# Two transformer layers: gated-linear and dilated attention, memory cross-attention, convolutional gated FFN

A Trainium2 kernel in raw Bass, and a series of changes to it. Each change is traced through the code, then its result is given.

The kernel runs as a series of phases, most of them an `ExitStack` that takes its own SBUF tensors and semaphores, opens one `nc.Block()` with a program for each engine it uses, and closes with semaphore clears and an all-engine barrier. Inside a phase the engines are ordered only by counted semaphores: each DMA load adds 16, and a compute step that signals adds 1. Matrix products of float32 data are mostly split into a high and a low float32r part and accumulated in PSUM as three products. In `ffn_phase` the 22 column chunks of each half are handled in 11 groups of two: up-projections fill PSUM banks 0 to 3, a three-tap convolution and a Silu gate follow on the scalar and vector engines, and down-projections pass through banks 4 to 7 and are added into `X`. `project_phase`, `attention_phase`, `gla_phase`, `merge_phase` and `out_phase` use the same pattern for the mixers.

## The inputs

The reference program's inputs, by name, type and shape:

~~~text
x: float32 [1, 1024, 1024]
mem: float32 [1, 256, 1024]
positions: int32 [1, 1024]
mem_norm: float32 [1024]
mix_norm: float32 [2, 1024]
xa_w_kv: float32 [2, 1024, 512]
xa_q_norm: float32 [2, 64]
xa_k_norm: float32 [2, 64]
ffn_norm: float32 [2, 1024]
ffn_w_up: float32 [2, 1024, 5632]
ffn_conv_w: float32 [2, 3, 5632]
ffn_conv_b: float32 [2, 5632]
ffn_w_down: float32 [2, 2816, 1024]
a_w_in: float32 [1024, 2576]
a_w_gate2: float32 [16, 384]
a_b_gate: float32 [384]
a_o_norm: float32 [192]
a_w_out: float32 [1024, 1024]
b_w_in: float32 [1024, 4864]
b_q_norm: float32 [128]
b_k_norm: float32 [128]
b_w_out: float32 [768, 1024]
c_w_in: float32 [1024, 2316]
c_conv_w: float32 [4, 1280]
c_conv_b: float32 [1280]
c_dt_bias: float32 [12]
c_a_log: float32 [12]
c_d: float32 [12]
c_norm: float32 [768]
c_w_out: float32 [1024, 1024]
d_w_in: float32 [1024, 3328]
d_lower_bounds: float32 [2, 768]
d_o_norm: float32 [128]
d_w_out: float32 [1024, 1024]
~~~

## The kernel

This version passes the check below. Parts that the changes do not touch are left out, as marked.

~~~python
import concourse.bass as bass
from concourse import mybir
from concourse.alu_op_type import AluOpType as ALU
import math
from contextlib import ExitStack
F32 = mybir.dt.float32
F32R = mybir.dt.float32r
ACT = mybir.ActivationFunctionType
AX = mybir.AxisListType
P = 128
D = 1024
SEQ = 1024
DC = D // P
TT = SEQ // P
HALF = 512
FF = 2816
FC = FF // P
GROUPS = FC // 2
BANKS = 8
def phase_semaphore(nc, ctx, name):
    s = ctx.enter_context(nc.semaphore(name))
    ctx.callback(nc.gpsimd.sem_clear, s)
    return s
def split_matmul(nc, out, lhs_hi, lhs_lo, rhs_hi, rhs_lo, start, stop):
    nc.tensor.matmul(out, lhs_hi, rhs_hi, start=start, stop=False)
    nc.tensor.matmul(out, lhs_hi, rhs_lo, start=False, stop=False)
    return nc.tensor.matmul(out, lhs_lo, rhs_hi, start=False, stop=stop)
def ffn_phase(nc, ph, psum, ident, X, hT_hi, hT_lo, w_up, conv_w, conv_b, w_down, x_out):
    with ExitStack() as ctx:
        ctx.callback(nc.all_engine_barrier)
        def sb(name, shape, dt=F32):
            return ctx.enter_context(nc.sbuf_tensor(f"{ph}_{name}", shape, dt))
        def sem(name):
            return phase_semaphore(nc, ctx, f"{ph}_{name}")
# ... lines 35 to 42 left out
        conv_out = [sb("conv_gate", [P, SEQ]), sb("conv_value", [P, SEQ])]
        taps_rows = sb("taps_rows", [2 * FC, 4, P])
        taps = sb("taps", [P, 4, 2 * FC])
        up_loaded = [sem("up_loaded_gate"), sem("up_loaded_value")]
        down_loaded = sem("down_loaded")
        taps_loaded = sem("taps_loaded")
        taps_turned = sem("taps_turned")
        taps_ready = sem("taps_ready")
        up_high = sem("up_high")
        up_split = sem("up_split")
# ... lines 53 to 68 left out
        def over_groups(eng, group):
            group(0, 0)
            group(1, 1)
            with eng.Fori(0, (GROUPS - 3) // 2) as it:
                group(it * 2 + 2, 0)
                group(it * 2 + 3, 1)
            group(GROUPS - 1, 0, last=True)
        def is_first(g):
            return isinstance(g, int) and g == 0
        block = ctx.enter_context(nc.Block())
        @block.sync
        def _(sp):
            for k in range(3):
                sp.dma_start(taps_rows[:, k, :], conv_w[k, :].rearrange("(c p) -> c p", p=P)).then_inc(taps_loaded, 16)
            sp.dma_start(taps_rows[:, 3, :], conv_b.rearrange("(c p) -> c p", p=P)).then_inc(taps_loaded, 16)
            def group(g, par, last=False):
                for c in range(2):
                    for j in range(2):
                        n = g * 4 + 2 * c + j
                        if not is_first(g) or c:
                            sp.wait_ge(up_split, n - 1)
                        sp.dma_start(up_raw[j][:, :, :],
                                     up_view[:, :, bass.ds(g * 2 * P + (j * FC + c) * P, P)]).then_inc(up_loaded[j], 16)
                if not is_first(g):
                    sp.wait_ge(down_split, g)
                sp.dma_start(down_raw[:, :, :], down_view[:, bass.ds(g * 2, 2), :]).then_inc(down_loaded, 16)
            over_groups(sp, group)
            for t in range(TT):
                sp.wait_ge(x_added, 2 * TT * (GROUPS - 1) + 2 * t + 2)
                sp.dma_start(x_out[t * P:(t + 1) * P, :], X[:, t, :]).then_inc(stored, 16)
            sp.wait_ge(stored, 16 * TT)
        @block.scalar
        def _(act):
            def high_up(n_slot, n):
                act.wait_ge(up_loaded[n_slot], n * 8 + (16 - 8 * n_slot))
                nc.scalar.activation(up_hi[n_slot][:, :, :], up_raw[n_slot][:, :, :], ACT.Copy).then_inc(up_high, 1)
            def high_down(g):
                act.wait_ge(down_loaded, g * 16 + 16)
                if not is_first(g):
                    act.wait_ge(down_done, g * (2 * TT))
                nc.scalar.activation(down_hi[:, :, :], down_raw[:, :, :], ACT.Copy).then_inc(down_high, 1)
            high_up(0, 0)
            high_up(1, 1)
            act.wait_ge(taps_ready, 1)
            def group(g, par, last=False):
                if not is_first(g):
                    high_down(g - 1)
                for c in range(2):
                    for j in range(2):
                        n = g * 4 + 2 * c + j
                        act.wait_ge(up_done, n + 1)
                        if not (last and c):
                            high_up(j, n + 2)
                        if not is_first(g) or c:
                            act.wait_ge(act_split, g * 2 + c)
                        f = g * 2 + (c + j * FC)
                        nc.scalar.activation(conv_out[j][:, :], ups[j], ACT.Identity,
                                             bias=taps[:, 3, bass.ds(f, 1)], scale=taps[:, 2, bass.ds(f, 1)]
                                             ).then_inc(conv_started, 1)
                        if j == 1:
                            act.wait_ge(conv_done, n)
                            nc.scalar.activation(conv_out[0][:, :], conv_out[0][:, :], ACT.Silu).then_inc(gate_done, 1)
                            act.wait_ge(prod_done, g * 2 + (c + 1))
                            if not is_first(g) and not (isinstance(g, int) and g == 1):
                                act.wait_ge(down_done, g * (2 * TT) - 2 * TT)
                            nc.scalar.activation(act_hi[par][:, c, :], conv_out[0][:, :], ACT.Copy).then_inc(act_high, 1)
            over_groups(act, group)
            high_down(GROUPS - 1)
        @block.vector
        def _(dve):
            dve.wait_ge(taps_turned, 1)
            nc.vector.tensor_copy(taps[:, :, :], psum[:, 4, 0:8 * FC].rearrange("p (k f) -> p k f", k=4)).then_inc(taps_ready, 1)
            def low_up(n_slot, n):
                dve.wait_ge(up_high, n + 1)
                nc.vector.tensor_tensor(up_lo[n_slot][:, :, :], up_raw[n_slot][:, :, :],
                                        up_hi[n_slot][:, :, :].bitcast(F32), ALU.subtract).then_inc(up_split, 1)
            def low_down(g):
                dve.wait_ge(down_high, g + 1)
                nc.vector.tensor_tensor(down_lo[:, :, :], down_raw[:, :, :], down_hi[:, :, :].bitcast(F32),
                                        ALU.subtract).then_inc(down_split, 1)
            def add_group(g, banks):
                for i in banks:
                    dve.wait_ge(down_done, g * (2 * TT) + i + 1)
                    xs = X[:, i // 2, (i % 2) * HALF:(i % 2 + 1) * HALF]
                    nc.vector.tensor_tensor(xs, xs, psum[:, 4 + i % 4, :], ALU.add).then_inc(x_added, 1)
            low_up(0, 0)
            low_up(1, 1)
            dve.wait_ge(taps_ready, 1)
            def group(g, par, last=False):
                if not is_first(g):
                    low_down(g - 1)
                for c in range(2):
                    for j in range(2):
                        n = g * 4 + 2 * c + j
                        if not (last and c):
                            low_up(j, n + 2)
                        f = g * 2 + (c + j * FC)
                        y = conv_out[j]
                        dve.wait_ge(conv_started, n + 1)
                        nc.vector.scalar_tensor_tensor(y[:, 1:SEQ], ups[j][:, 0:SEQ - 1], taps[:, 1, bass.ds(f, 1)],
                                                       y[:, 1:SEQ], ALU.mult, ALU.add).then_inc(conv_tap, 1)
                        dve.wait_ge(conv_tap, n + 1)
                        nc.vector.scalar_tensor_tensor(y[:, 2:SEQ], ups[j][:, 0:SEQ - 2], taps[:, 0, bass.ds(f, 1)],
                                                       y[:, 2:SEQ], ALU.mult, ALU.add).then_inc(conv_done, 1)
                    if c and not is_first(g):
                        add_group(g - 1, range(0, 4))
                    dve.wait_ge(conv_done, g * 4 + 2 * c + 2)
                    dve.wait_ge(gate_done, g * 2 + (c + 1))
                    nc.vector.tensor_tensor(conv_out[0][:, :], conv_out[0][:, :], conv_out[1][:, :],
                                            ALU.mult).then_inc(prod_done, 1)
                    if c and not is_first(g):
                        add_group(g - 1, range(4, 8))
                    dve.wait_ge(prod_done, g * 2 + (c + 1))
                    dve.wait_ge(act_high, g * 2 + (c + 1))
                    nc.vector.tensor_tensor(act_lo[par][:, c, :], conv_out[0][:, :],
                                            act_hi[par][:, c, :].bitcast(F32), ALU.subtract).then_inc(act_split, 1)
                if not is_first(g):
                    add_group(g - 1, range(8, 2 * TT))
            over_groups(dve, group)
            low_down(GROUPS - 1)
            add_group(GROUPS - 1, range(2 * TT))
        @block.tensor
        def _(pe):
            pe.wait_ge(taps_loaded, 64)
            for k in range(4):
                turn = nc.tensor.transpose(psum[:, 4, k * 2 * FC:(k + 1) * 2 * FC], taps_rows[:, k, :],
                                           ident[0:2 * FC, 0:2 * FC])
            turn.then_inc(taps_turned, 1)
            pe.wait_ge(taps_ready, 1)
            def down_group(g, par):
                pe.wait_ge(act_split, g * 2 + 2)
                pe.wait_ge(down_split, g + 1)
                for i in range(2 * TT):
                    t, half = i // 2, i % 2
                    if not is_first(g) or i >= 4:
                        pe.wait_ge(x_added, g * (2 * TT) + (i - 3))
                    for c in range(2):
                        tok = slice(t * P, (t + 1) * P)
# ... lines 207 to 210 left out
            def group(g, par, last=False):
                for c in range(2):
                    for j in range(2):
                        n = g * 4 + 2 * c + j
                        pe.wait_ge(up_split, n + 1)
                        if not is_first(g) or c:
                            pe.wait_ge(conv_done, n - 1)
                        for d in range(DC):
                            for w, h, first, final in ((up_hi, hT_hi, d == 0, False), (up_hi, hT_lo, False, False),
                                                       (up_lo, hT_hi, False, d == DC - 1)):
                                for half in range(2):
                                    mm = nc.tensor.matmul(psum[:, 2 * j + half, :], w[j][:, d, :],
                                                          h[:, d, half * HALF:(half + 1) * HALF],
                                                          start=first, stop=final)
                        mm.then_inc(up_done, 1)
                if not is_first(g):
                    down_group(g - 1, 1 - par)
            over_groups(pe, group)
            down_group(GROUPS - 1, (GROUPS - 1) % 2)
EPS = 1e-6
N_MEM = 256
XA_HEADS, XA_DIM = 4, 64
D_XA = XA_HEADS * XA_DIM
D_MIX = 768
GLA_HEADS, GLA_DK, GLA_DV, GLA_RANK = 4, 96, 192, 16
CHUNK = 64
DIL_DIM, DIL_HEADS = 128, 4
D_DIL = DIL_DIM * DIL_HEADS
DILATIONS = (1, 4, 16)
NEG = -1e30
class Norm:
    def __init__(self, nc, ctx, ph, psum, bank0, ident, gain_t, neg_half, out_hi, out_lo):
        self.nc, self.psum, self.bank0, self.ident = nc, psum, bank0, ident
        self.gain_t, self.neg_half, self.hi, self.lo = gain_t, neg_half, out_hi, out_lo
        def sb(name, shape):
            return ctx.enter_context(nc.sbuf_tensor(f"{ph}_{name}", shape, F32))
        def sem(name):
            return phase_semaphore(nc, ctx, f"{ph}_{name}")
# ... lines 249 to 260 left out
    def act_scale(self, act, t, rows):
        nc, buf = self.nc, self.scaled_rows[t % 2]
        if t >= 2:
            act.wait_ge(self.turned, t - 1)
        nc.scalar.activation(buf[:, :], rows, ACT.Square, accum_out=self.sums[:, t:t + 1]).then_inc(self.squared, 1)
        act.wait_ge(self.rstd_ready, t + 1)
        nc.scalar.activation(buf[:, :], rows, ACT.Copy, scale=self.rstd[:, t:t + 1]).then_inc(self.scaled, 1)
# ... lines 268 to 273 left out
    def pe(self, pe, t):
# ... lines 275 to 277 left out
        for d in range(DC):
            turn = self.nc.tensor.transpose(self.psum[:, self.bank0 + 2 * (t % 2) + d // 4, (d % 4) * P:(d % 4 + 1) * P],
                                            self.scaled_rows[t % 2][:, d * P:(d + 1) * P], self.ident[:, :])
        turn.then_inc(self.turned, 1)
    def dve_gain(self, dve, t):
        dve.wait_ge(self.turned, t + 1)
# ... lines 284 to 296 left out
def norm_phase(nc, ph, psum, ident, neg_half, rows_dram, tiles, gain, out_hi, out_lo):
    with ExitStack() as ctx:
        ctx.callback(nc.all_engine_barrier)
        rows = [ctx.enter_context(nc.sbuf_tensor(f"{ph}_rows{i}", [P, D], F32)) for i in range(2)]
        gain_t = ctx.enter_context(nc.sbuf_tensor(f"{ph}_gain", [P, DC], F32))
        loaded = [phase_semaphore(nc, ctx, f"{ph}_loaded{i}") for i in range(2)]
        gain_loaded = phase_semaphore(nc, ctx, f"{ph}_gain_loaded")
# ... lines 304 to 306 left out
        def _(sp):
            for t in range(tiles):
                if t >= 2:
                    sp.wait_ge(norm.scaled, t - 1)
                sp.dma_start(rows[t % 2][:, :], rows_dram[t * P:(t + 1) * P, :]).then_inc(loaded[t % 2], 16)
        @block.scalar
        def _(act):
            act.dma_start(gain_t[:, :], gain.rearrange("(d p) -> p d", p=P), allow_slow_non_contiguous=True).then_inc(gain_loaded, 16)
            for t in range(tiles):
                act.wait_ge(loaded[t % 2], 16 * (t // 2 + 1))
                norm.act_scale(act, t, rows[t % 2][:, :])
                if t >= 1:
                    norm.act_high(act, t - 1)
            norm.act_high(act, tiles - 1)
        @block.gpsimd
        def _(pool):
            for t in range(tiles):
                norm.pool(pool, t)
        @block.tensor
        def _(pe):
            for t in range(tiles):
                norm.pe(pe, t)
        @block.vector
        def _(dve):
            dve.wait_ge(gain_loaded, 16)
            for t in range(tiles):
                norm.dve_gain(dve, t)
                norm.dve_low(dve, t)
def out_phase(nc, ph, psum, ident, neg_half, XY, chunks, w_out, x_dram, gain, out_hi, out_lo):
    with ExitStack() as ctx:
        ctx.callback(nc.all_engine_barrier)
        def sb(name, shape, dt=F32):
            return ctx.enter_context(nc.sbuf_tensor(f"{ph}_{name}", shape, dt))
        def sem(name):
            return phase_semaphore(nc, ctx, f"{ph}_{name}")
# ... lines 342 to 359 left out
        def _(sp):
            for k in range(chunks):
                if k >= 2:
                    sp.wait_ge(w_split, k - 1)
                sp.dma_start(w_raw[k % 2][:, :], w_out[k * P:(k + 1) * P, :]).then_inc(w_loaded[k % 2], 16)
            for t in range(TT):
                if t >= 1:
                    sp.wait_ge(x_ready, 2 * t)
                sp.dma_start(x_old[:, :], x_dram[t * P:(t + 1) * P, :]).then_inc(x_loaded, 16)
# ... lines 369 to 372 left out
        def _(act):
            act.dma_start(gain_t[:, :], gain.rearrange("(d p) -> p d", p=P), allow_slow_non_contiguous=True).then_inc(gain_loaded, 16)
            def y_part(t):
                act.wait_ge(y_turned, t + 1)
                if t >= 1:
                    act.wait_ge(summed, 2 * t)
                nc.scalar.activation(y_hi[:, :, :], y_cols(t), ACT.Copy).then_inc(y_high, 1)
            for k in range(chunks):
                act.wait_ge(w_loaded[k % 2], 16 * (k // 2 + 1))
                nc.scalar.activation(w_hi[:, k, :], w_raw[k % 2][:, :], ACT.Copy).then_inc(w_high, 1)
                if k == 0:
                    y_part(0)
            for t in range(TT):
                if t + 1 < TT:
                    y_part(t + 1)
                act.wait_ge(x_ready, 2 * t + 2)
                norm.act_scale(act, t, XY[:, t, :])
                if t >= 1:
                    norm.act_high(act, t - 1)
            norm.act_high(act, TT - 1)
        @block.gpsimd
        def _(pool):
            for t in range(TT):
                norm.pool(pool, t)
        @block.vector
        def _(dve):
# ... lines 399 to 419 left out
            norm.dve_low(dve, TT - 1)
        @block.tensor
        def _(pe):
            def y_turn(t):
                if t >= 2:
                    pe.wait_ge(x_ready, 2 * t - 2)
                for k in range(chunks):
                    turn = nc.tensor.transpose(psum[:, 2 * (t % 2) + k // 4, (k % 4) * P:(k % 4 + 1) * P],
                                               XY[:, t, k * P:(k + 1) * P], ident[:, :])
                turn.then_inc(y_turned, 1)
            y_turn(0)
            for t in range(TT):
                if t + 1 < TT:
                    y_turn(t + 1)
                pe.wait_ge(y_split, t + 1)
                for half in range(2):
                    cols = slice(half * HALF, (half + 1) * HALF)
                    for k in range(chunks):
                        if t == 0 and half == 0:
                            pe.wait_ge(w_split, k + 1)
                        last = split_matmul(nc, psum[:, 2 * (t % 2) + half, :], y_hi[:, k, :], y_lo[:, k, :],
                                            w_hi[:, k, cols], w_lo[:, k, cols], k == 0, k == chunks - 1)
                    last.then_inc(summed, 1)
                if t >= 1:
                    norm.pe(pe, t - 1)
            norm.pe(pe, TT - 1)
def project_phase(nc, ph, psum, ident, neg_half, tiles, stat_hi, stat_lo, blocks, extra_loads=()):
# ... lines 447 to 463 left out
    gates_before, n = [], 0
    for b in blocks:
        gates_before.append(n)
        n += tiles * (b["kind"] == "gate")
    with ExitStack() as ctx:
        ctx.callback(nc.all_engine_barrier)
        def sb(name, shape, dt=F32):
            return ctx.enter_context(nc.sbuf_tensor(f"{ph}_{name}", shape, dt))
        def sem(name):
            return phase_semaphore(nc, ctx, f"{ph}_{name}")
        width = max(b["w"].shape[1] for b in blocks)
        w_raw = [sb(f"w_raw{i}", [P, half_d, width]) for i in range(2)]
        w_hi = [sb(f"w_hi{i}", [P, half_d, width], F32R) for i in range(2)]
        w_lo = [sb(f"w_lo{i}", [P, half_d, width], F32R) for i in range(2)]
        w_loaded = [sem(f"w_loaded{i}") for i in range(2)]
        extra_loaded = sem("extra_loaded")
        w_high, w_split = sem("w_high"), sem("w_split")
        first_read = sem("first_read")
        done = sem("done")
        gate_free = sem("gate_gained")
        if n_heads:
            hw = max(b["w"].shape[1] for b in blocks if b["kind"] == "heads")
            squares = sb("squares", [P, 2, hw])
            sums = sb("head_sums", [P, 2, 4])
            rstd = sb("head_rstd", [P, 2, 4])
            rows = sb("head_rows", [P, hw])
            roped = [sb(f"head_roped{i}", [P, hw]) for i in range(3)]
            cross = sb("rope_cross", [P, hw])
        squared, mean, rstd_ready = sem("squared"), sem("mean"), sem("rstd_ready")
        rows_ready, link = sem("rows_ready"), sem("rope_link")
        turned, turn_out = sem("turned"), sem("turn_out")
        free = {"act": sem("freed_by_act"), "dve": rows_ready}
        def bank_of(T):
            b, t = divmod(T, tiles)
            g = t // 3
            return 3 * ((b * n_groups + g) % 2) + t % 3
        block = ctx.enter_context(nc.Block())
        @block.sync
        def _(sp):
            for out, src in extra_loads:
                sp.dma_start(out, src).then_inc(extra_loaded, 16)
            for s in range(2 * len(blocks)):
                b, kh = divmod(s, 2)
                w = blocks[b]["w"]
                if s >= 2:
                    sp.wait_ge(w_split, s - 1)
                sp.dma_start(w_raw[kh][:, :, 0:w.shape[1]],
                             w.rearrange("(d p) n -> p d n", p=P)[:, kh * half_d:(kh + 1) * half_d, :]).then_inc(w_loaded[kh], 16)
        def slots_free(eng, s):
            b, kh = divmod(s, 2)
            if b >= 1:
                if kh == 0:
                    eng.wait_ge(first_read, b)
                else:
                    eng.wait_ge(done, tiles * b)
        def over_tiles(split, tile, turn):
            split(0)
            split(1)
            before = []
            for b in range(len(blocks)):
                for g, group in enumerate(groups):
                    if g == n_groups - 1 and b + 1 < len(blocks):
                        split(2 * b + 2)
                    for t in group:
                        tile(b, t)
                    if g == n_groups - 1 and b + 1 < len(blocks):
                        split(2 * b + 3)
                    for bt in before:
                        turn(*bt)
                    before = [(b, t) for t in group]
            for bt in before:
                turn(*bt)
        @block.scalar
        def _(act):
# ... lines 538 to 545 left out
            def tile(b, t):
                blk, T = blocks[b], b * tiles + t
                n = blk["w"].shape[1]
                acc = psum[:, bank_of(T), 0:n]
                act.wait_ge(done, T + 1)
                if blk["kind"] == "heads":
                    H, dim = heads_before[T], blk["dim"]
                    if H >= 2:
                        act.wait_ge(rows_ready, H - 1)
                    for h in range(n // dim):
                        nc.scalar.activation(squares[:, H % 2, h * dim:(h + 1) * dim], acc[:, h * dim:(h + 1) * dim], ACT.Square,
                                             accum_out=sums[:, H % 2, h:h + 1]).then_inc(squared, 1)
                else:
                    nc.scalar.activation(blk["dest"](t), acc, ACT.Silu if blk["kind"] == "gate" else ACT.Copy).then_inc(free["act"], 1)
            def turn(b, t):
                blk, T = blocks[b], b * tiles + t
                if blk["kind"] != "heads":
                    return
                H, n = heads_before[T], blk["w"].shape[1]
                act.wait_ge(turned, H + 1)
                for i, (dst, src) in enumerate(blk["dest"](t, psum[:, 6 + H % 2, 0:n])):
                    ins = nc.scalar.activation(dst, src, ACT.Copy)
                ins.then_inc(turn_out, 1)
            over_tiles(split, tile, turn)
        @block.gpsimd
        def _(pool):
            n_sq = 0
            for b, blk in enumerate(blocks):
                if blk["kind"] != "heads":
                    continue
                for t in range(tiles):
                    H, nh, dim = heads_before[b * tiles + t], blk["w"].shape[1] // blk["dim"], blk["dim"]
                    n_sq += nh
                    s, r = sums[:, H % 2, 0:nh], rstd[:, H % 2, 0:nh]
                    pool.wait_ge(squared, n_sq)
                    if H >= 2:
                        pool.wait_ge(rows_ready, H - 1)
                    nc.gpsimd.tensor_scalar(s, s, 1.0 / dim, EPS, ALU.mult, ALU.add).then_inc(mean, 1)
                    pool.wait_ge(mean, H + 1)
                    nc.gpsimd.tensor_tensor(r, s, neg_half[:, 0:nh], ALU.pow).then_inc(rstd_ready, 1)
        @block.vector
        def _(dve):
# ... lines 588 to 596 left out
            def tile(b, t):
                blk, T = blocks[b], b * tiles + t
                n = blk["w"].shape[1]
                acc = psum[:, bank_of(T), 0:n]
                if blk["kind"] == "gate":
                    dve.wait_ge(free["act"], freed[T][1])
# ... lines 603 to 605 left out
                if blk["kind"] != "heads":
                    return
                H, dim = heads_before[T], blk["dim"]
                nh, buf = n // dim, rows if blk.get("rope") else roped[H % 3]
                dve.wait_ge(rstd_ready, H + 1)
                if H >= 3:
# ... lines 612 to 635 left out
            over_tiles(split, tile, lambda b, t: None)
        @block.tensor
        def _(pe):
            before = []
            def turns():
                for b, t in before:
# ... lines 642 to 648 left out
                    for i in range(n // P):
                        ins = nc.tensor.transpose(psum[:, 6 + H % 2, i * P:(i + 1) * P],
                                                  roped[H % 3][:, i * P:(i + 1) * P], ident[:, :])
                    ins.then_inc(turned, 1)
            for b, blk in enumerate(blocks):
                n = blk["w"].shape[1]
                for g, group in enumerate(groups):
                    G = b * n_groups + g
# ... lines 657 to 662 left out
                    for kh in range(2):
                        pe.wait_ge(w_split, 2 * b + kh + 1)
                        for t in group:
# ... lines 666 to 670 left out
                            if kh == 1:
                                last.then_inc(done, 1)
                        if kh == 0 and g == n_groups - 1:
                            last.then_inc(first_read, 1)
                    turns()
                    before[:] = [(b, t) for t in group]
            turns()
def attention_phase(nc, ph, psum, ident, scale, units, stage_tile=None, lse=None):
    U = len(units)
    with ExitStack() as ctx:
        ctx.callback(nc.all_engine_barrier)
        def sb(name, shape, dt=F32):
            return ctx.enter_context(nc.sbuf_tensor(f"{ph}_{name}", shape, dt))
        def sem(name):
            return phase_semaphore(nc, ctx, f"{ph}_{name}")
        S, T, O = 3, 2, 2
        masked = [sb(f"masked{i}", [P, 2 * P]) for i in range(3)]
        probs = [sb(f"probs{i}", [P, 2 * P]) for i in range(3)]
        probs_t = [sb(f"probs_t{i}", [P, 2 * P]) for i in range(3)]
        top = sb("top", [P, U])
# ... lines 691 to 703 left out
        logged, lse_done = sem("logged"), sem("lse_done")
        block = ctx.enter_context(nc.Block())
        T_LAG, O_LAG = 2, 3
        @block.tensor
        def _(pe):
            for i in range(U + O_LAG):
                if i < U:
                    q, k, n, mask, vals, out = units[i]
                    if i >= S:
                        pe.wait_ge(topped, i - S + 1)
                    nc.tensor.matmul(psum[:, i % S, 0:n], q, k, start=True, stop=True).then_inc(scored, 1)
                u = i - T_LAG
                if 0 <= u < U:
# ... lines 717 to 720 left out
                    for c in range(n // P):
                        ins = nc.tensor.transpose(psum[:, S + u % T, c * P:(c + 1) * P], probs[u % 3][:, c * P:(c + 1) * P], ident[:, :])
                    ins.then_inc(turned, 1)
                u = i - O_LAG
                if 0 <= u < U:
# ... lines 726 to 729 left out
                    for c, v in enumerate(vals):
                        ins = nc.tensor.matmul(psum[:, S + T + u % O, 0:v.shape[-1]], probs_t[u % 3][:, c * P:(c + 1) * P], v,
                                               start=c == 0, stop=c == len(vals) - 1)
                    ins.then_inc(mixed, 1)
# ... lines 734 to 758 left out
        def _(act):
            for i in range(U + O_LAG):
                if i < U:
                    n = units[i][2]
                    act.wait_ge(negated, i + 1)
                    if i >= 3:
                        act.wait_ge(turned, i - 2)
                    nc.scalar.activation(probs[i % 3][:, 0:n], masked[i % 3][:, 0:n], ACT.Exp, bias=neg_top[:, i:i + 1],
                                         scale=scale, accum_out=total[:, i:i + 1]).then_inc(expd, 1)
                u = i - O_LAG
                if 0 <= u < U:
                    w, out = units[u][4][0].shape[-1], units[u][5]
                    act.wait_ge(mixed, u + 1)
                    act.wait_ge(inverted, u + 1)
                    if stage_tile is not None and u >= 8 and u % 4 == 0:
                        act.wait_ge(stored, 16 * stage_tile.parts * (u // 4 - 1))
                    nc.scalar.activation(out, psum[:, S + T + u % O, 0:w], ACT.Copy, scale=inv[:, u:u + 1]).then_inc(out_done, 1)
            if lse is not None:
                act.wait_ge(inverted, U)
                nc.scalar.activation(total[:, :], total[:, :], ACT.Ln).then_inc(logged, 1)
        if stage_tile is not None:
            @block.sync
            def _(sp):
                for t in range(U // 4):
                    sp.wait_ge(out_done, 4 * t + 4)
                    if t >= 1:
                        sp.wait_ge(stored, 16 * stage_tile.parts * t)
                    stage_tile(sp, t, stored)
                sp.wait_ge(lse_done, 1)
                n = stage_tile.parts * (U // 4)
                n += stage_tile.store_lse(sp, stored)
                sp.wait_ge(stored, 16 * n)
def gla_phase(nc, ph, psum, ident, neg_half, hT_hi, hT_lo, w_in, w_gate2, b_gate, V, Y):
    DK, DV, PAIRS, CH = GLA_DK, GLA_DV, SEQ // P, SEQ // CHUNK
    QK = 2 * DK
    with ExitStack() as ctx:
        ctx.callback(nc.all_engine_barrier)
        def sb(name, shape, dt=F32):
            return ctx.enter_context(nc.sbuf_tensor(f"{ph}_{name}", shape, dt))
        def sem(name):
            return phase_semaphore(nc, ctx, f"{ph}_{name}")
# ... lines 800 to 835 left out
        PER_HEAD = [("att", "act")] * 2 + [("cross", "dve")] + [("keys", "act")] * 2 + [("delta", "state")] * 4 + [("out", "dve")] * 4
# ... lines 837 to 857 left out
        def _(sp):
            sp.dma_start(gate2[:, :], w_gate2).then_inc(small_loaded, 16)
            sp.dma_start(bias[:, :], b_gate.rearrange("(h k) -> k h", k=DK), allow_slow_non_contiguous=True).then_inc(small_loaded, 16)
            off = 2 * GLA_HEADS * DK + D_MIX
            sp.dma_start(w_raw[:, :, 0:P], w_view[:, :, off:off + P]).then_inc(w_loaded, 16)
            for h in range(GLA_HEADS):
                sp.wait_ge(w_split, h + 1)
                for part in range(2):
                    sp.dma_start(w_raw[:, :, part * DK:(part + 1) * DK],
                                 w_view[:, :, (part * GLA_HEADS + h) * DK:(part * GLA_HEADS + h + 1) * DK]).then_inc(w_loaded, 16)
        @block.gpsimd
        def _(pool):
            nc.gpsimd.memset(keep[:, :], 1.0).then_inc(kept, 1)
            pool.wait_ge(kept, 1)
            nc.gpsimd.memset(keep[:, :].rearrange("p (c i) -> p c i", i=CHUNK)[:, :, 0:1], 0.0).then_inc(kept, 1)
            for h in range(GLA_HEADS):
                pool.wait_ge(*freed(first_of[h] + 1))
                pool.wait_ge(*freed(first_of[h] + 2))
                nc.gpsimd.affine_select(out=att[:, :, :], in_=att[:, :, :], compare_op=ALU.is_ge, fill=0.0, base=0,
                                        pattern=[[0, PAIRS], [1, P]], channel_multiplier=-1).then_inc(masked, 1)
                pool.wait_ge(squared, PAIRS * (h + 1))
                nc.gpsimd.tensor_scalar(sums[:, :], sums[:, :], 1.0 / DV, EPS, ALU.mult, ALU.add).then_inc(mean, 1)
                pool.wait_ge(mean, h + 1)
                nc.gpsimd.tensor_tensor(rstd[:, :], sums[:, :], neg_half[:, 0:PAIRS], ALU.pow).then_inc(rstd_ready, 1)
# ... lines 882 to 1025 left out
        def _(pe):
# ... lines 1027 to 1049 left out
            def mix(h):
                f = first_of[h]
                pe.wait_ge(qk_used, h + 1)
                for i in range(2):
                    ring_wait(f + i)
                    for c in range(4):
                        tok = slice((4 * i + c) * P, (4 * i + c + 1) * P)
                        mm = nc.tensor.matmul(bank(f + i)[:, c * P:(c + 1) * P], k_mid[:, tok], q_mid[:, tok], start=True, stop=True)
                    mm.then_inc(mixed, 1)
                ring_wait(f + 2)
                for p in range(PAIRS):
                    mm = nc.tensor.matmul(bank(f + 2)[0:CHUNK, p * CHUNK:(p + 1) * CHUNK], k_out[:, p * P:p * P + CHUNK],
                                          q_in[:, p * P + CHUNK:(p + 1) * P], start=True, stop=True)
                mm.then_inc(mixed, 1)
                pe.wait_ge(factored, h + 1)
                for i in range(2):
                    ring_wait(f + 3 + i)
                    for c in range(4):
                        p = 4 * i + c
                        mm = nc.tensor.transpose(bank(f + 3 + i)[:, c * DK:(c + 1) * DK], k_out[:, p * P:(p + 1) * P], ident[0:DK, 0:DK])
                    mm.then_inc(mixed, 1)
                for p in range(PAIRS - 1):
# ... lines 1072 to 1074 left out
                    pe.wait_ge(by_act, freed(f + 3 + p // 4)[1])
                    mm = nc.tensor.matmul(bank(i)[0:DK, (p % 2) * DV:(p % 2 + 1) * DV], k_rows[:, p, :],
                                          V[:, p, h * DV:(h + 1) * DV], start=True, stop=True)
                    if p % 2 or p == PAIRS - 2:
                        mm.then_inc(mixed, 1)
                pe.wait_ge(masked, h + 1)
                for p in range(PAIRS):
# ... lines 1082 to 1084 left out
                    out = bank(i)[:, (p % 2) * DV:(p % 2 + 1) * DV]
                    mm = nc.tensor.matmul(out, att[:, p, :], V[:, p, h * DV:(h + 1) * DV], start=True, stop=p == 0)
                    if p:
                        pe.wait_ge(state_ready, (PAIRS - 1) * h + p)
                        mm = nc.tensor.matmul(out, q_in[:, p * P:(p + 1) * P], state[:, p, :], start=False, stop=True)
                    if p % 2:
                        mm.then_inc(mixed, 1)
            project(0)
            project(1)
            gate(0)
            for h in range(GLA_HEADS):
                if h + 1 < GLA_HEADS:
                    project(h + 2)
                    gate(h + 1)
                mix(h)
def merge_phase(nc, ph, sources, lses, Y):
    G = len(sources)
    with ExitStack() as ctx:
        ctx.callback(nc.all_engine_barrier)
        def sb(name, shape):
            return ctx.enter_context(nc.sbuf_tensor(f"{ph}_{name}", shape, F32))
        def sem(name):
            return phase_semaphore(nc, ctx, f"{ph}_{name}")
        logs = sb("logs", [P, G, TT, DIL_HEADS])
        top, inv = sb("top", [P, TT, DIL_HEADS]), sb("inv", [P, TT, DIL_HEADS])
        outs = [sb(f"outs{i}", [P, G, D_DIL]) for i in range(2)]
        logs_loaded, link, expd = sem("logs_loaded"), sem("link"), sem("expd")
        loaded = [sem(f"loaded{i}") for i in range(2)]
        added = sem("added")
        block = ctx.enter_context(nc.Block())
        @block.sync
        def _(sp):
            for g in range(G):
                sp.dma_start(logs[:, g, :, :], lses[g].rearrange("(t p) h -> p t h", p=P)).then_inc(logs_loaded, 16)
            for t in range(TT):
                if t >= 2:
                    sp.wait_ge(added, t - 1)
                for g in range(G):
                    sp.dma_start(outs[t % 2][:, g, :], sources[g][t * P:(t + 1) * P, :]).then_inc(loaded[t % 2], 16)
        @block.scalar
        def _(act):
            act.wait_ge(link, 3)
            nc.scalar.activation(logs[:, :, :, :], logs[:, :, :, :], ACT.Exp).then_inc(expd, 1)
# ... lines 1128 to 1155 left out
                        else:
                            ins = nc.vector.scalar_tensor_tensor(Y[:, t, cols], o, w, Y[:, t, cols], ALU.mult, ALU.add)
                    if g + 1 < G:
                        chain(ins)
                ins.then_inc(added, 1)
            dve.wait_ge(added, TT)
def rope_phase(nc, ph, neg_half, positions, inv_freq, cos, sin):
    HD = DIL_DIM // 2
    with ExitStack() as ctx:
        ctx.callback(nc.all_engine_barrier)
        def sb(name, shape, dt=F32):
            return ctx.enter_context(nc.sbuf_tensor(f"{ph}_{name}", shape, dt))
        def sem(name):
            return phase_semaphore(nc, ctx, f"{ph}_{name}")
        pos_i, pos = sb("pos_i", [P, TT], mybir.dt.int32), sb("pos", [P, TT])
        freq = sb("freq", [P, HD])
        turns = sb("turns", [P, TT, HD])
        angle = sb("angle", [P, TT, HD])
        loaded, link, reduced, sined = sem("loaded"), sem("link"), sem("reduced"), sem("sined")
        block = ctx.enter_context(nc.Block())
        @block.sync
        def _(sp):
            sp.dma_start(pos_i[:, :], positions[0, :].rearrange("(t p) -> p t", p=P), allow_slow_non_contiguous=True).then_inc(loaded, 16)
            sp.dma_start(freq[:, :], inv_freq.partition_broadcast(P)).then_inc(loaded, 16)
        @block.vector
        def _(dve):
# ... lines 1182 to 1192 left out
            ROUND = 1.5 * 2 ** 23
# ... lines 1194 to 1207 left out
        def _(act):
            for i, out in enumerate((sin, cos)):
                act.wait_ge(reduced, i + 1)
                nc.scalar.activation(out[:, :, :], out[:, :, :], ACT.Sin).then_inc(sined, 1)
            act.wait_ge(sined, 2)
APART_STEP = 8
def setup_phase(nc, psum, ident, neg_half, band, split, zeros, keys0, broadcasts):
    with ExitStack() as ctx:
        ctx.callback(nc.all_engine_barrier)
        done = phase_semaphore(nc, ctx, "setup_done")
        loaded = phase_semaphore(nc, ctx, "setup_loaded")
        parity = phase_semaphore(nc, ctx, "setup_parity")
        apart = ctx.enter_context(nc.sbuf_tensor("apart", [P, P], mybir.dt.int32))
        block = ctx.enter_context(nc.Block())
        @block.vector
        def _(dve):
            dve.wait_ge(done, APART_STEP)
            nc.vector.tensor_scalar(apart[:, :], apart[:, :], 1, None, ALU.bitwise_and).then_inc(parity, 1)
            dve.wait_ge(parity, 1)
            nc.vector.tensor_scalar(split[:, :], apart[:, :], NEG, None, ALU.mult).then_inc(parity, 1)
        @block.sync
        def _(sp):
            for out, row in broadcasts:
                sp.dma_start(out, row.partition_broadcast(P)).then_inc(loaded, 16)
            sp.wait_ge(loaded, 16 * len(broadcasts))
# ... lines 1233 to 1268 left out
def save_phase(nc, ph, pairs):
    with ExitStack() as ctx:
        ctx.callback(nc.all_engine_barrier)
        saved = phase_semaphore(nc, ctx, f"{ph}_saved")
        block = ctx.enter_context(nc.Block())
        @block.sync
        def _(sp):
            for out, src in pairs:
                sp.dma_start(out, src).then_inc(saved, 16)
            sp.wait_ge(saved, 16 * len(pairs))
def build(nc, a, out):
    with ExitStack() as ctx:
        def sb(name, shape, dt=F32, c=ctx):
            return c.enter_context(nc.sbuf_tensor(name, shape, dt))
        psum = ctx.enter_context(nc.psum_tensor("psum", [P, BANKS, HALF], F32))
# ... lines 1284 to 1289 left out
        XY = sb("XY", [P, TT, D])
        def dram(name, shape):
            return nc.dram_tensor(name, shape, F32, kind="Internal").ap()
# ... lines 1293 to 1331 left out
        with ExitStack() as c:
            xqT = sb("xqT0", [P, 2, SEQ], F32, c)
            with ExitStack() as c2:
                V = sb("gla_v", [P, TT, D_MIX], F32, c2)
# ... lines 1336 to 1338 left out
                B = 2 * GLA_DV
# ... lines 1340 to 1352 left out
        with ExitStack() as c:
# ... lines 1354 to 1356 left out
            V = XY[:, :, 0:D_DIL]
# ... lines 1358 to 1402 left out
def xa_phase(nc, ph, psum, ident, ctx, keys_d, vals_d, units):
    keys = ctx.enter_context(nc.sbuf_tensor(f"{ph}_keys", [P, XA_HEADS, N_MEM], F32))
    vals = ctx.enter_context(nc.sbuf_tensor(f"{ph}_vals", [P, 2, D_XA], F32))
    save_phase(nc, ph, [(keys[:, :, :].rearrange("p h n -> p (h n)"), keys_d), (vals[:, :, :].rearrange("p h n -> p (h n)"), vals_d)])
    attention_phase(nc, ph, psum, ident, float(XA_DIM) ** -0.5, units(keys, vals))
_INS = ["x", "mem", "positions", "mem_norm", "mix_norm", "xa_w_kv", "xa_q_norm", "xa_k_norm", "ffn_norm", "ffn_w_up",
        "ffn_conv_w", "ffn_conv_b", "ffn_w_down", "a_w_in", "a_w_gate2", "a_b_gate", "a_o_norm", "a_w_out",
        "b_w_in", "b_q_norm", "b_k_norm", "b_w_out"]
def kernel(**inputs):
# ... lines 1412 to 1420 left out
    for name, x in given.items():
        arrays[f"in_{name}_dram"] = x
        aps[name] = nc.dram_tensor(f"in_{name}_dram", x.shape, _mybir.dt.from_np(x.dtype), kind="ExternalInput").ap()
    out = nc.dram_tensor("out_0_dram", (1, SEQ, D), F32, kind="ExternalOutput").ap()
# ... lines 1425 to 1428 left out
~~~

## The check

Each version is built for the chip and then run in the instruction-level simulator with its race detector on. The run must end, and the outputs must be finite and agree with the reference within bounds. A version can fail by a data race (a PSUM bank conflict among them), a semaphore race, a deadlock, NaN or inf, wrong values, a read of memory that it has not written, or a refusal by the build. The simulator fills memory that was never written with NaN and refuses most reads of bytes that still belong to an earlier tile.

## Change 1, to the kernel above

~~~diff
--- before.py
+++ after.py
@@ -78,9 +78,6 @@
         block = ctx.enter_context(nc.Block())
         @block.sync
         def _(sp):
-            for k in range(3):
-                sp.dma_start(taps_rows[:, k, :], conv_w[k, :].rearrange("(c p) -> c p", p=P)).then_inc(taps_loaded, 16)
-            sp.dma_start(taps_rows[:, 3, :], conv_b.rearrange("(c p) -> c p", p=P)).then_inc(taps_loaded, 16)
             def group(g, par, last=False):
                 for c in range(2):
                     for j in range(2):
@@ -107,6 +104,9 @@
                 if not is_first(g):
                     act.wait_ge(down_done, g * (2 * TT))
                 nc.scalar.activation(down_hi[:, :, :], down_raw[:, :, :], ACT.Copy).then_inc(down_high, 1)
+            for k in range(3):
+                act.dma_start(taps_rows[:, k, :], conv_w[k, :].rearrange("(c p) -> c p", p=P)).then_inc(taps_loaded, 16)
+            act.dma_start(taps_rows[:, 3, :], conv_b.rearrange("(c p) -> c p", p=P)).then_inc(taps_loaded, 16)
             high_up(0, 0)
             high_up(1, 1)
             act.wait_ge(taps_ready, 1)
~~~

The change moves the four loads of `taps_rows` in `ffn_phase` from the sync queue to the scalar queue, where they precede `high_up(0, 0)`. Two things are to be checked: whether `pe.wait_ge(taps_loaded, 64)` is met only when all four loads have landed, and whether the scalar queue issues these loads before any wait that depends on `taps_ready`.

The scalar queue issues three loads in `for k in range(3)` and one of `conv_b`, each with `.then_inc(taps_loaded, 16)`, and the sync queue's four are gone. The sum is 64, and no load can supply more than 16, so one missing engine of one load leaves 63 or less. The Trainium skill's page "DMA: Bandwidth & Descriptors" states that the full 16 means all data landed, and that loads issued from ACT are hardware-generated as those from SP are. `pe.wait_ge(taps_loaded, 64)` therefore stands for all four slices `taps_rows[:, 0, :]` to `taps_rows[:, 3, :]`.

In the scalar program no wait precedes the four loads. Then `high_up(0, 0)` and `high_up(1, 1)` each wait for 16 on their `up_loaded`, which sync's first two weight loads supply without waiting, since `not is_first(g) or c` is false there. Only then comes `act.wait_ge(taps_ready, 1)`. The chain runs from loads to transposes, `taps_turned`, the vector copy and `taps_ready`; its start lies ahead of the scalar wait, so it is no circle.

Verdict: it passes the check.

Result: the version passed the check.

## Change 2, to the kernel above

~~~diff
--- before.py
+++ after.py
@@ -470,7 +470,7 @@
         def sb(name, shape, dt=F32):
             return ctx.enter_context(nc.sbuf_tensor(f"{ph}_{name}", shape, dt))
         def sem(name):
-            return phase_semaphore(nc, ctx, f"{ph}_{name}")
+            return ctx.enter_context(nc.semaphore(f"{ph}_{name}"))
         width = max(b["w"].shape[1] for b in blocks)
         w_raw = [sb(f"w_raw{i}", [P, half_d, width]) for i in range(2)]
         w_hi = [sb(f"w_hi{i}", [P, half_d, width], F32R) for i in range(2)]
@@ -483,7 +483,7 @@
         gate_free = sem("gate_gained")
         if n_heads:
             hw = max(b["w"].shape[1] for b in blocks if b["kind"] == "heads")
-            squares = sb("squares", [P, 2, hw])
+            squares = sb("squares", [P, P])
             sums = sb("head_sums", [P, 2, 4])
             rstd = sb("head_rstd", [P, 2, 4])
             rows = sb("head_rows", [P, hw])
@@ -553,7 +553,7 @@
                     if H >= 2:
                         act.wait_ge(rows_ready, H - 1)
                     for h in range(n // dim):
-                        nc.scalar.activation(squares[:, H % 2, h * dim:(h + 1) * dim], acc[:, h * dim:(h + 1) * dim], ACT.Square,
+                        nc.scalar.activation(squares[:, 0:dim], acc[:, h * dim:(h + 1) * dim], ACT.Square,
                                              accum_out=sums[:, H % 2, h:h + 1]).then_inc(squared, 1)
                 else:
                     nc.scalar.activation(blk["dest"](t), acc, ACT.Silu if blk["kind"] == "gate" else ACT.Copy).then_inc(free["act"], 1)
@@ -678,7 +678,6 @@
 def attention_phase(nc, ph, psum, ident, scale, units, stage_tile=None, lse=None):
     U = len(units)
     with ExitStack() as ctx:
-        ctx.callback(nc.all_engine_barrier)
         def sb(name, shape, dt=F32):
             return ctx.enter_context(nc.sbuf_tensor(f"{ph}_{name}", shape, dt))
         def sem(name):
~~~

The change stops clearing `project_phase`'s semaphores, shrinks `squares` to one `[P, P]` buffer, and removes `attention_phase`'s closing `all_engine_barrier`. Two things are to be checked: whether every semaphore that `project_phase` hands back holds zero when a later phase counts on it, and whether `attention_phase`'s `sem_clear` calls on gpsimd are ordered before any later phase's use of those semaphores.

In `project_phase`, `sem` now registers no clear, so `w_loaded[kh]`, which gains 16 per block, leaves the phase at `16 * len(blocks)`. That count can be met only after the phase's exit. In `attention_phase`, the barrier callback was registered first and so ran last, behind the gpsimd clears; its removal also bears only on what follows that phase's exit. The change has a third edit, inside a single tile, which breaks whatever surrounds the phase.

The scalar `tile` waits for `done` and, from `H >= 2`, for `rows_ready`, then runs `for h in range(n // dim)` with no wait inside. Each activation used to write its own columns `h * dim:(h + 1) * dim`; each now writes `squares[:, 0:dim]`. The increment of `squared` is waited on by gpsimd, not by the scalar engine between heads. The Trainium skill's page "ScalarE: Activation LUTs" states that back-to-back ACTIVATEs overlap by about 93 ns, so head 1 writes while head 0 may be unfinished: an unordered write pair on `squares`. The statistic travels in `accum_out`, one column per head, so on a chip only scratch would overlap; the race detector still refuses it.

Verdict: it fails with a data race.

Result: the version failed with a data race.

~~~text
RaceCondition: Single-core race (core 0)
WRITE(kv_squares) without proper synchronization with prior op WRITE(kv_squares) which is Activation instruction #11, but this WRITE is only synchronized with Activation instructions through #9.
Prior Instruction I-254 : ACT Activation wait:S[kv_done]>=1 out=[dt.float32@kv_squares_set:[[128, 128], [1, 64]], dt.float32@kv_head_sums_set:[[8, 128], [1, 1]]] in=[dt.float32@psum_set:[[4096, 128], [1, 64]], 0, 1, 0] func=ActivationFunctionType.Square  update:S[kv_squared]++1
Current Instruction I-255 : ACT Activation out=[dt.float32@kv_squares_set:[[128, 128], [1, 64]], dt.float32@kv_head_sums_set+1:[[8, 128], [1, 1]]] in=[dt.float32@psum_set+64:[[4096, 128], [1, 64]], 0, 1, 0] func=ActivationFunctionType.Square  update:S[kv_squared]++1
~~~

## Change 3, on top of change 1

~~~diff
--- before.py
+++ after.py
@@ -136,8 +136,6 @@
             high_down(GROUPS - 1)
         @block.vector
         def _(dve):
-            dve.wait_ge(taps_turned, 1)
-            nc.vector.tensor_copy(taps[:, :, :], psum[:, 4, 0:8 * FC].rearrange("p (k f) -> p k f", k=4)).then_inc(taps_ready, 1)
             def low_up(n_slot, n):
                 dve.wait_ge(up_high, n + 1)
                 nc.vector.tensor_tensor(up_lo[n_slot][:, :, :], up_raw[n_slot][:, :, :],
@@ -153,6 +151,8 @@
                     nc.vector.tensor_tensor(xs, xs, psum[:, 4 + i % 4, :], ALU.add).then_inc(x_added, 1)
             low_up(0, 0)
             low_up(1, 1)
+            dve.wait_ge(taps_turned, 1)
+            nc.vector.tensor_copy(taps[:, :, :], psum[:, 4, 0:8 * FC].rearrange("p (k f) -> p k f", k=4)).then_inc(taps_ready, 1)
             dve.wait_ge(taps_ready, 1)
             def group(g, par, last=False):
                 if not is_first(g):
@@ -189,12 +189,12 @@
             add_group(GROUPS - 1, range(2 * TT))
         @block.tensor
         def _(pe):
-            pe.wait_ge(taps_loaded, 64)
-            for k in range(4):
-                turn = nc.tensor.transpose(psum[:, 4, k * 2 * FC:(k + 1) * 2 * FC], taps_rows[:, k, :],
-                                           ident[0:2 * FC, 0:2 * FC])
-            turn.then_inc(taps_turned, 1)
-            pe.wait_ge(taps_ready, 1)
+            def turn_taps():
+                pe.wait_ge(taps_loaded, 64)
+                for k in range(4):
+                    turn = nc.tensor.transpose(psum[:, 4, k * 2 * FC:(k + 1) * 2 * FC], taps_rows[:, k, :],
+                                               ident[0:2 * FC, 0:2 * FC])
+                turn.then_inc(taps_turned, 1)
             def down_group(g, par):
                 pe.wait_ge(act_split, g * 2 + 2)
                 pe.wait_ge(down_split, g + 1)
@@ -223,6 +223,10 @@
                                                           h[:, d, half * HALF:(half + 1) * HALF],
                                                           start=first, stop=final)
                         mm.then_inc(up_done, 1)
+                        if is_first(g) and c == 0 and j == 0:
+                            turn_taps()
+                if isinstance(g, int) and g == 1:
+                    pe.wait_ge(taps_ready, 1)
                 if not is_first(g):
                     down_group(g - 1, 1 - par)
             over_groups(pe, group)
~~~

The change moves the tap transposes behind the first up-projection, the copy into `taps` behind two `low_up` calls, and the tensor engine's `taps_ready` wait ahead of `down_group(0)`. Two things are to be checked: whether PSUM bank 4 stays untouched by `down_group` until the copy has read it, and whether the tensor, vector and scalar waits up to `taps_ready` form no cycle.

The transposes write columns 0 to 175 of bank 4. Up-projections write bank `2 * j + half`, which is 0 to 3. Down-projection results sit in `4 + i % 4`, as `add_group` reads them, so `down_group(0, 0)` is the next user of bank 4. It is called from `group(1, 1)`, directly behind `pe.wait_ge(taps_ready, 1)`. `taps_ready` is added by the vector copy when it completes, so bank 4 has been read by then. The copy itself waits for `taps_turned`, carried by the fourth transpose; the Trainium skill's page "TensorE: Matmul & The Clock Gate" states that matmuls complete in program order.

The scalar program issues the four tap loads, then `high_up(0, 0)` and `high_up(1, 1)`, before its `taps_ready` wait. These make `up_high` 2, so both `low_up` calls pass and `up_split` reaches 2. The tensor engine needs only 1 for `n` = 0 and has no `conv_done` wait at `c` = 0; it runs 48 matmuls, waits for `taps_loaded` to reach 64, which no other wait holds back, and turns the taps. The vector copy then adds `taps_ready`, releasing scalar and vector. No step of this chain needs `taps_ready` earlier.

Verdict: it passes the check.

Result: the version passed the check.
